# A change to a kernel

A Trainium2 kernel in raw Bass. Each change is traced through the code before it is run; then its result is given, and at the end why.

## The inputs

From the reference program:

~~~python
D_MODEL = 1024
BATCH = 1
SEQ = 256
DEPTH = 1
MEM_LEN = 256
N_BRANCH = 3
MIX_W = D_MODEL // 2
CONV_K = 3
SB_HEADS = 8
SB_HEAD_DIM = MIX_W // SB_HEADS
SB_BLOCK = 128
RET_HEADS = 4
RET_HEAD_DIM = MIX_W // RET_HEADS
RET_CHUNK = 128
XA_HEADS = 4
XA_HEAD_DIM = D_MODEL // XA_HEADS
D_FF = 4 * D_MODEL
ROPE_BASE = 10000.0
EPS = 1e-6
SPLIT_POINTS = tuple(MIX_W * i for i in range(1, 11))
IN_COLS = 10 * MIX_W + N_BRANCH * D_MODEL
DEPTH_2 = 2
N_A_LAYERS = DEPTH_2 // 2
N_B_LAYERS = DEPTH_2 - N_A_LAYERS
DN_ALPHA = (2 * DEPTH_2) ** 0.25
DN_BETA = (8 * DEPTH_2) ** -0.25
SSD_EXPAND = 2
SSD_D_INNER = SSD_EXPAND * D_MODEL
SSD_HEAD_DIM = 64
SSD_N_HEADS = SSD_D_INNER // SSD_HEAD_DIM
SSD_N_GROUPS = 8
SSD_HEADS_PER_GROUP = SSD_N_HEADS // SSD_N_GROUPS
SSD_D_STATE = 128
SSD_CONV = 4
SSD_CHUNK = 128
SSD_GN = SSD_N_GROUPS * SSD_D_STATE
SSD_CONV_DIM = SSD_D_INNER + 2 * SSD_GN
SSD_IN_DIM = 2 * SSD_D_INNER + 2 * SSD_GN + SSD_N_HEADS
SSD_DT_MIN = 0.001
def setup_inputs(seed=0):
    out = dict(first_inputs(seed))
    for name, value in second_inputs(seed + 1).items():
        if name != "x":
            out[name + "_2"] = value
    return out
def setup_inputs(seed=0):
    import zlib
    import numpy as np
    out = dict(_drawn_inputs(seed))
    spreads = {}
    factors = {'b_gate': 8.0,
     'conv_b': 5.17,
     'ret_norm_g': 8.0,
     'norm_xa_g': 8.0,
     'norm_mem_g': 8.0,
     'norm_mlp_g': 3.18,
     'ssd_conv_b_2': 5.761,
     'ssd_D_2': 3.034,
     'ssd_norm_g_2': 7.69,
     'kv_norm_g_2': 8.0,
     'q_norm_g_2': 8.0,
     'ffn_conv_b_2': 6.644}
    for name, (base, spread) in spreads.items():
        noise = np.random.default_rng([zlib.crc32(name.encode()), seed]).standard_normal(out[name].shape)
        drawn = base * np.exp(spread * noise) if base else spread * noise
        out[name] = __import__('jax').numpy.asarray(drawn.astype(out[name].dtype))
    for name, factor in factors.items():
        out[name] = (out[name] * factor).astype(out[name].dtype)
    return out
~~~

## The kernel

This version passes the check below. Parts that the changes do not touch are left out, as marked.

~~~python
import math
from contextlib import ExitStack
import concourse.bass as bass
import numpy as np
from concourse import mybir
F32 = mybir.dt.float32
F32R = mybir.dt.float32r
I32 = mybir.dt.int32
ALU = mybir.AluOpType
ACT = mybir.ActivationFunctionType
AX_X = mybir.AxisListType.X
P = 128
T = 256
NT = T // P
D = 1024
KD = D // P
MIX = D // 2
SB_HEADS, SB_DIM = 8, 64
RET_HEADS, RET_DIM = 4, 128
XA_HEADS, XA_DIM = 4, 256
D_FF = 4 * D
INNER = 2 * D
SSD_HEADS, SSD_P, SSD_GROUPS = 32, 64, 8
XBC = INNER + 2 * SSD_GROUPS * P
MLA_HEADS, NOPE, ROPE = 8, 128, 64
Q_RANK, KV_RANK = 384, 256
FFN = 2816
FFN_TILES = FFN // P
ALPHA = 4 ** 0.25
# ... lines 30 to 39 stand in the diff
    for h in range(SSD_HEADS):
        steps.append(("head", h))
        if h % 8 == 2 and h > 8:
            steps += [("none", 0), ("norm", h // 8 - 1)]
        if h % 8 == 3 and h > 8:
            steps += [("none", 0), ("yT", h // 8 - 1)]
    steps.append(("tail", SSD_HEADS))
# ... lines 47 to 53 stand in the diff
    c = np.zeros((P, C_END), np.float32)
    c[:, C_IDENT:C_TRI] = np.eye(P)
# ... lines 56 to 63 stand in the diff
    a[:, A_M3:A_D3] = np.concatenate([strict, np.ones((P, P)), strict], 1)
    gamma = np.log1p(-np.exp2(-5.0 - np.arange(RET_HEADS)))
    for h in range(RET_HEADS):
        rel = np.arange(T)[None, :] - i[:, None]
        decay = np.where(rel >= 0, np.exp(np.maximum(rel, 0) * gamma[h]), 0.0) * RET_DIM ** -0.5
        a[:, A_D3 + h * TRI:A_D3 + (h + 1) * TRI] = np.concatenate([decay, decay[:, :P]], 1)
    half = RET_DIM // 2
# ... lines 71 to 80 left out
        self.units, self.at = [], {}
        self.drains, self.fills = [0] * 8, [0] * 8
        self.use = {}
        self.turn, self.summed = 0, 0
    def unit(self, key, w, k0, kt, c0, n):
        assert key not in self.at, key
        self.at[key] = len(self.units)
        self.units.append((w.rearrange("(k p) n -> p k n", p=P)[:, k0:k0 + kt, c0:c0 + n], kt, n))
    def gemm(self, key, unit, bank=None):
        if bank is None:
            bank, self.turn = self.turn, (self.turn + 1) % 4
        assert key not in self.use, key
        self.use[key] = (bank, self.drains[bank], ("unit", self.at[unit]))
        self.drains[bank] += 1
    def small(self, key, bank):
        assert key not in self.use, key
        self.use[key] = (bank, self.drains[bank], ("fill", self.fills[bank]))
# ... lines 98 to 100 left out
        assert key not in self.use, key
        self.use[key] = (bank, self.drains[bank], (signal, value))
# ... lines 103 to 176 left out
    def quad(name, weights, kchunks, banks):
        for k in range(kchunks):
            for c in range(2):
                p.unit((name, k, c), weights, 4 * k, 4, 512 * c, 512)
        p.sums(name, [(name, kchunks - 1, c) for c in range(2)], banks)
# ... lines 182 to 206 left out
    def mlp_up(g):
        p.unit(("up", g), w["w_up"][0], 0, KD, 256 * g, 256)
        p.gemm(("up", g), ("up", g), g % 3)
    def mlp_down(g):
        p.unit(("down", g), w["w_down"][0], 2 * g, 2, 0, D)
# ... lines 212 to 260 left out
        up, down = w["ffn_up_2"][layer], w["ffn_down_2"][layer]
# ... lines 262 to 311 left out
def build(nc, w, out):
    plan_ = plan(w)
    use, at, units = plan_.use, plan_.at, plan_.units
    ctx = ExitStack()
    with ctx:
        def sb(name, shape, dt=F32):
            return ctx.enter_context(nc.sbuf_tensor(name, shape, dt))
        def sem(name):
            return ctx.enter_context(nc.semaphore(name))
        with ExitStack() as landing:
            raw = [landing.enter_context(nc.sbuf_tensor(f"raw{i}", [P, UNIT], F32)) for i in range(SLOTS)]
        wlo = [sb(f"wlo{i}", [P, UNIT], F32R) for i in range(SLOTS)]
        whi = [sb(f"whi{i}", [P, UNIT], F32R) for i in range(SLOTS)]
# ... lines 325 to 331 stand in the diff
        rows = sb("rows", [P, 4, D])
        xn = sb("xn", [P, NT, D])
# ... lines 334 to 348 stand in the diff
            n = int(np.prod(shape))
            assert off + n <= ARENA, (off, n)
# ... lines 351 to 354 left out
        ident, tri, mask3, invf = cst[:, C_IDENT:C_TRI], cst[:, C_TRI:C_MASK], cst[:, C_MASK:C_BIG], cst[:, C_INVF:C_END]
# ... lines 356 to 374 left out
        pvraw = room(S0, 5, P)
        memN = room(8320, NT, D)
        h1N = room(6272, NT, D)
        hN = room(10368, NT, D)
# ... lines 379 to 384 left out
        bcT, xsN, szN = room(0, 16, T), room(4096, NT, INNER), room(8192, NT, INNER)
# ... lines 386 to 389 left out
        dec = [room(14336 + TRI * b, TRI) for b in range(3)] + [crow[:, :]]
# ... lines 391 to 398 left out
        bank = [ctx.enter_context(nc.psum_tensor(f"bank{i}", [P, 512], F32)) for i in range(8)]
        landed = [sem(f"landed{i}") for i in range(SLOTS)]
        hi_split, lo_split = sem("hi_split"), sem("lo_split")
        unit_used = sem("unit_used")
        bank_summed = sem("bank_summed")
        filled = [sem(f"filled{i}") for i in range(8)]
        drained = [sem(f"drained{i}") for i in range(8)]
        x_in = [sem(f"x_in{t}") for t in range(NT)]
        ident_in = sem("ident_in")
        cst_in, cst_a_in, pv_in = sem("cst_in"), sem("cst_a_in"), sem("pv_in")
        mem_in, small_in, pos_in = sem("mem_in"), sem("small_in"), sem("pos_in")
        row_in = [sem(f"row_in{s}") for s in range(4)]
        act_step, dve_step = sem("act_step"), sem("dve_step")
        pool_step = sem("pool_step")
        x_hi = sem("x_hi")
# ... lines 414 to 426 stand in the diff
        def view(buf, kt, n):
            return buf[:, 0:kt * n].rearrange("p (k n) -> p k n", k=kt)
        def wait_bank(eng, key):
            b, _, (kind, n) = use[key]
            if kind == "unit":
                eng.wait_ge(unit_used, n + 1)
            elif kind == "fill":
                eng.wait_ge(filled[b], n + 1)
            else:
                eng.wait_ge({"sb_av": sb_av, "ssd_y": ssd_y, "m_o": m_o, "bank_summed": bank_summed}[kind], n)
            return bank[b]
        def wait_drained(eng, key):
            b, n, _ = use[key]
            eng.wait_ge(drained[b], n + 1)
# ... lines 441 to 449 left out
        def _(sp):
            x_tiles = w["x"][0].rearrange("(t p) n -> p t n", p=P)
            sp.dma_start(xn[:, 0, :], x_tiles[:, 0, :]).then_inc(x_in[0], 16)
            for u, (src, kt, n) in enumerate(units):
                if u >= SLOTS:
                    sp.wait_ge(unit_used, u - SLOTS + 1)
                sp.dma_start(view(raw[u % SLOTS], kt, n), src).then_inc(landed[u % SLOTS], 16)
# ... lines 457 to 463 stand in the diff
        def _(pool):
            def row(slot, vector, n=D):
                dst = rows[:, slot:slot + n // D, :].rearrange("p s n -> p (s n)")
                pool.dma_start(dst, vector.partition_broadcast(P)).then_inc(row_in[slot], 16)
            powers = [0]
            def rsqrt_tiles():
                for t in range(NT):
                    powers[0] += 1
                    pool.wait_ge(ms_ready, powers[0])
                    nc.gpsimd.tensor_tensor(rstd[:, t:t + 1], ms[:, t:t + 1], mhalf[:, t:t + 1], ALU.pow).then_inc(rstd_ready, 1)
            def rsqrt(n, first=0):
# ... lines 475 to 477 left out
                nc.gpsimd.tensor_tensor(rstd[:, c], ms[:, c], mhalf[:, c], ALU.pow).then_inc(rstd_ready, 1)
            def after_norm(n):
                pool.wait_ge(normed, 4 * (n + 1))
# ... lines 481 to 483 left out
            rsqrt_tiles()
            blocks = [(0, 0, w["ssd_conv_w_2"].rearrange("a j (c p) -> (a j c) p", p=P)),
                      (3, 8, w["ffn_conv_b_2"].rearrange("a (c p) -> (a c) p", p=P)),
# ... lines 487 to 493 stand in the diff
            for blk, r0, src in blocks:
                pool.dma_start(pvraw[r0:r0 + src.shape[0], blk, :], src).then_inc(pv_in, 16)
            pos = w["positions_2"][0].rearrange("(t p o) -> p t o", p=P, o=1)
            for t in range(NT):
                pool.dma_start(pos_i[:, t:t + 1], pos[:, t, :]).then_inc(pos_in, 16)
# ... lines 499 to 505 stand in the diff
            pool.dma_start(row_ret, w["ret_norm_g"][0].partition_broadcast(P)).then_inc(small_in, 16)
            rsqrt(8)
# ... lines 508 to 511 left out
            after_norm(0)
            row(0, w["final_g"])
            rsqrt_tiles()
# ... lines 515 to 535 stand in the diff
            rsqrt(2, 2)
            rsqrt_tiles()
            rsqrt_tiles()
        @block.scalar
        def _(act):
            A = nc.scalar.activation
            steps, parts, nxt = [0], [0], [0]
            def mark(ins):
                ins.then_inc(act_step, 1)
                steps[0] += 1
            def chain(ins):
                mark(ins)
                act.wait_ge(act_step, steps[0])
            def split(u):
                _, kt, n = units[u]
# ... lines 551 to 556 left out
            def part(dst, src):
                A(dst, src, ACT.Copy).then_inc(x_hi, 1)
                parts[0] += 1
            def part_bank(dst, key, n=2):
                part(dst, pair(wait_bank(act, key), n))
            def copy_bank(dst, key, src):
                b = wait_bank(act, key)
                A(dst, src(b), ACT.Copy).then_inc(drained[use[key][0]], 1)
            def xT_parts(name, dst):
                for j in range(4):
                    part_bank(dst[:, 2 * j:2 * j + 2, :], (name, j))
            act.dma_start(xn[:, 1, :], w["x"][0].rearrange("(t p) n -> p t n", p=P)[:, 1, :]).then_inc(x_in[1], 16)
            act.dma_start(ident, w["constants"][:, C_IDENT:C_TRI]).then_inc(ident_in, 16)
# ... lines 570 to 572 left out
            for name, dst in (("sq", sqT), ("sk", skT)):
                for j in range(2):
                    hi()
# ... lines 576 to 582 stand in the diff
            A(identr[:, :], ident, ACT.Copy).then_inc(cst_r, 1)
            A(bigr[:, :], cst[:, C_BIG:C_INVF], ACT.Copy).then_inc(cst_r, 1)
            act.wait_ge(sin_arg, 2)
            A(sinm[:, :, :], sinm[:, :, :], ACT.Sin).then_inc(sin_done, 1)
            A(cosm[:, :, :], cosm[:, :, :], ACT.Sin).then_inc(sin_done, 1)
# ... lines 588 to 662 left out
            for k in range(XA_HEADS + 3):
# ... lines 664 to 666 left out
                if 1 <= k <= XA_HEADS:
# ... lines 668 to 670 left out
                    for t in range(NT):
                        e = A(xp[i % 2][:, t, :], b[:, T * t:T * t + T], ACT.Exp, bias=nmx[:, i % 2, t:t + 1],
                              scale=XA_DIM ** -0.5, accum_out=rsum[:, i % 2, t:t + 1])
                    e.then_inc(drained[use[("xs", i)][0]], 1)
                if 2 <= k <= XA_HEADS + 1:
                    copy_bank(xpT[k % 2], ("xp", k - 2), pair)
                if k >= 3:
# ... lines 678 to 684 stand in the diff
                A(up_r[g % 3], pair(b), ACT.Relu).then_inc(drained[g % 3], 1)
                wait_drained(act, key)
                A(up_s[g % 3], up_r[g % 3], ACT.Square).then_inc(up_sq, 1)
                act.wait_ge(up_sq, g + 1)
                A(r_hi[:, 2 * (g % 3):2 * (g % 3) + 2, :], up_s[g % 3], ACT.Copy).then_inc(x_hi, 1)
# ... lines 690 to 708 left out
            for m in range(16):
# ... lines 710 to 717 left out
                for ct in range(2):
                    A(scv[m % 2][:, ct, :], b[:, T * ct:T * ct + T], ACT.Identity, scale=pv[:, 96 + tile + ct:97 + tile + ct],
                      bias=pv[:, 520 + tile + ct:521 + tile + ct])
                A(spad[m % 2][:, :, 3:3 + T], pair(b), ACT.Copy).then_inc(drained[use[key][0]], 1)
                if m == 0:
                    wait_drained(act, "dt")
                    chain(A(dtv[:, :, :], dtb[:, :, :], ACT.Abs))
                    chain(A(dtv[:, :, :], dtv[:, :, :], ACT.Exp, scale=-1.0))
                    A(dtv[:, :, :], dtv[:, :, :], ACT.Ln, bias=1.0).then_inc(dt_log, 1)
                    act.wait_ge(small_in, 96)
# ... lines 728 to 734 stand in the diff
            xs_copy(6)
            nc.scalar.preload_act_table_set("exp_and_others")
            for u in range(SSD_UNITS):
# ... lines 738 to 756 stand in the diff
                            tile = 4 * (h % 2) + 2 * j
                            if h >= 2:
                                act.wait_ge(unit_used, at[("so", h - 2, 1)] + 1)
# ... lines 760 to 762 left out
            def ffn_first(layer, g, x):
# ... lines 764 to 768 left out
                for ct in range(2):
                    tile = FFN_TILES * x + 2 * g + ct
                    wcol, bcol = 128 + 132 * layer + 88 + tile, 392 + 44 * layer + tile
                    A(fcv[p_][x][:, ct, :], b[:, T * ct:T * ct + T], ACT.Identity, scale=pv[:, wcol:wcol + 1],
                      bias=pv[:, bcol:bcol + 1])
# ... lines 774 to 846 left out
        def _(dve):
            V = nc.vector
            steps, parts, nxt, powers = [0], [0], [0], [0]
            def mark(ins):
                ins.then_inc(dve_step, 1)
                steps[0] += 1
            def chain(ins):
                mark(ins)
                dve.wait_ge(dve_step, steps[0])
# ... lines 856 to 865 left out
            def part(dst_lo, src, dst_hi):
                parts[0] += 1
                dve.wait_ge(x_hi, parts[0])
                return V.tensor_tensor(dst_lo, src, dst_hi.bitcast(F32), ALU.subtract)
# ... lines 870 to 872 left out
            def xT_parts(name, lo_, hi_):
                for j in range(4):
                    part_bank(lo_, hi_, (name, j), slice(2 * j, 2 * j + 2))
            def done(key):
                return drained[use[key][0]]
# ... lines 878 to 882 left out
            def inverse(n, eps, rms, first=0):
                dve.wait_ge(dve_step, steps[0])
                c = slice(first, first + n)
                if rms:
                    chain(V.tensor_tensor(msq[:, c], mv[:, c, 0], mv[:, c, 0], ALU.mult))
                    V.scalar_tensor_tensor(ms[:, c], msq[:, c], eps, mv[:, c, 1], ALU.add, ALU.add).then_inc(ms_ready, 1)
                else:
                    V.tensor_scalar(ms[:, c], mv[:, c, 1], eps, None, ALU.add).then_inc(ms_ready, 1)
                powers[0] += 1
                return powers[0]
            def wait_inverse(k):
                dve.wait_ge(rstd_ready, k)
            halves = (slice(0, 512), slice(512, D))
            def tile_inverse(t, eps, rms):
                dve.wait_ge(dve_step, steps[0])
                m, v = mv[:, t, 0:1], mv[:, t, 1:2]
                if rms:
                    chain(V.tensor_tensor(msq[:, t:t + 1], m, m, ALU.mult))
                    V.scalar_tensor_tensor(ms[:, t:t + 1], msq[:, t:t + 1], eps, v, ALU.add, ALU.add).then_inc(ms_ready, 1)
                else:
                    V.tensor_scalar(ms[:, t:t + 1], v, eps, None, ALU.add).then_inc(ms_ready, 1)
# ... lines 904 to 907 left out
            def rms_out(dst, src, slot, uses, last=NT - 1):
                dve.wait_ge(row_in[slot], 16 * uses)
                for t in range(NT):
                    wait_inverse(powers[0] - (NT - 1) + t)
# ... lines 912 to 925 stand in the diff
                    wait_drained(dve, key)
                    mark(V.bn_stats(bn[:, t, c, :], x_))
                    if c == 1:
                        dve.wait_ge(dve_step, steps[0])
                        mark(V.bn_aggr(mv[:, t, :], bn[:, t, 0:2, :]))
                        tile_inverse(t, eps, rms)
                        if after_tile is not None and t == 0:
                            after_tile()
            def layer_norm(name, gain, bias, alpha=ALPHA):
                def scale(t):
                    mark(V.scalar_tensor_tensor(xn[:, t, :], xn[:, t, :], mv[:, t, 0:1], rows[:, gain[0], :], ALU.subtract, ALU.mult))
                dve.wait_ge(row_in[gain[0]], 16 * gain[1])
                dve.wait_ge(row_in[bias[0]], 16 * bias[1])
                residual(name, LN_EPS, False, alpha, lambda: scale(0))
                for t in range(NT):
                    if t:
                        scale(t)
                    wait_inverse(powers[0] - (NT - 1) + t)
                    dve.wait_ge(dve_step, steps[0])
                    for c in halves:
                        V.scalar_tensor_tensor(xn[:, t, c], xn[:, t, c], rstd[:, t:t + 1], rows[:, bias[0], c], ALU.mult, ALU.add)\
                            .then_inc(normed, 1)
# ... lines 948 to 1118 left out
            for k in range(XA_HEADS + 3):
# ... lines 1120 to 1130 left out
                        V.tensor_scalar(xp[i % 2][:, t, :], xp[i % 2][:, t, :], rinv[:, i % 2, t:t + 1], None, ALU.mult)\
                            .then_inc(xa_p, 1)
                if k >= 3:
# ... lines 1134 to 1143 stand in the diff
                dve.wait_ge(x_hi, mlp_parts + g + 1)
                V.tensor_tensor(r_lo[:, s, :], up_s[g % 3], r_hi[:, s, :].bitcast(F32), ALU.subtract).then_inc(up_lo, 1)
            for g in range(2):
                lo()
                mlp_part(g)
            lo()
            for g in range(2, MLP_GROUPS):
                lo()
# ... lines 1152 to 1164 stand in the diff
                key = ("bc", m) if m < 8 else ("xc", m - 8)
# ... lines 1166 to 1184 stand in the diff
                        y = scv[m % 2][:, ct, :]
                        ins = V.scalar_tensor_tensor(y, spad[m % 2][:, ct, tap:tap + T], pv[:, 32 * tap + tile + ct:32 * tap + tile + ct + 1],
                                                     y, ALU.mult, ALU.add)
                        if tap:
                            mark(ins)
                    if tap:
                        dve.wait_ge(dve_step, steps[0])
                ins.then_inc(s_conv, 1)
                if m == 0:
                    b = wait_bank(dve, "dt")
                    V.tensor_tensor(dtb[:, :, :], b[:, 0:2 * SSD_HEADS].rearrange("p (t h) -> p t h", t=NT),
                                    row_dt[:, :].unsqueeze(1).to_broadcast([P, NT, SSD_HEADS]), ALU.add).then_inc(done("dt"), 1)
# ... lines 1197 to 1220 left out
            def gate(q):
                for t in range(NT):
                    y = yN[q % 2][:, t, :]
                    wait_drained(dve, ("y", q, t))
                    wait_drained(dve, ("zz", q, t))
                    mark(V.tensor_tensor(y, y, szN[:, t, MIX * q:MIX * q + MIX], ALU.mult))
            def group_stats(q):
                dve.wait_ge(dve_step, steps[0])
                groups = [(2 * t + g, yN[q % 2][:, t, 256 * g:256 * g + 256]) for t in range(NT) for g in range(2)]
                for i, y in groups:
                    mark(V.bn_stats(bn[:, i, 0, :], y))
# ... lines 1232 to 1238 stand in the diff
                gains = rows[:, 2:4, :].rearrange("p s n -> p (s n)")
                for t in range(NT):
# ... lines 1241 to 1245 left out
            prepare(0)
            for u in range(SSD_UNITS):
# ... lines 1248 to 1253 stand in the diff
                            add_sums(q - 1)
                        wait_drained(dve, ("row", h))
                        b = wait_bank(dve, ("CB", h // 4))
                        V.tensor_tensor(dec[h % 4], dec[h % 4], b[:, 0:TRI], ALU.mult)\
                            .then_inc(done(("CB", h // 4)) if h % 4 == 3 else s_w, 1)
# ... lines 1259 to 1275 left out
            def ffn_taps(layer, g, x):
                key = ("fu", layer, g, x)
                wait_drained(dve, key)
                for tap in (1, 0):
                    for ct in range(2):
# ... lines 1281 to 1283 left out
                        ins = V.scalar_tensor_tensor(y, fpad[g % 2][x][:, ct, tap:tap + T], pv[:, wcol:wcol + 1], y, ALU.mult, ALU.add)
# ... lines 1285 to 1353 left out
            for a in range(4):
# ... lines 1355 to 1357 left out
                cs = [c_[:, :, :].unsqueeze(2).to_broadcast([P, NT, 2, 32]) for c_ in (cosm, sinm)]
# ... lines 1359 to 1366 left out
            scale = (NOPE + ROPE) ** -0.5
            blocks = (slice(0, P), slice(P, TRI))
            for k in range(MLA_HEADS + 3):
                if k < MLA_HEADS:
                    b = wait_bank(dve, ("ms", k))
                    V.scalar_tensor_tensor(mss[k % 2], b[:, 0:TRI], scale, mask3, ALU.mult, ALU.add).then_inc(done(("ms", k)), 1)
# ... lines 1373 to 1382 left out
                if k >= 4 and k % 2 == 0:
                    j = (k - 4) // 2
                    part_bank(h_lo, h_hi, ("mo", j), slice(2 * j, 2 * j + 2))
            for _ in range(3):
                lo()
            layer_norm(lambda c, t: ("ao", c, t), (3, 2), (0, 4))
            ffn_pads()
            xT_parts("h7", h_lo, h_hi)
            lo()
            ffn(1)
            layer_norm(lambda c, t: ("ffn", 1, c, t), (1, 4), (2, 4))
        @block.tensor
        def _(pe):
            M = nc.tensor.matmul
            halves_normed = [0]
            def claim(key):
                b, n, _ = use[key]
                if n:
                    pe.wait_ge(drained[b], n)
                return bank[b]
            def fill(key):
                return filled[use[key][0]]
            def three(o, a_hi, a_lo, b_hi, b_lo, start, stop_):
                M(o, a_hi, b_hi, start=start, stop=False)
                M(o, a_hi, b_lo, start=False, stop=False)
                return M(o, a_lo, b_hi, start=False, stop=stop_)
            def weights(u):
                _, kt, n = units[u]
                pe.wait_ge(lo_split, u + 1)
                return view(whi[u % SLOTS], kt, n), view(wlo[u % SLOTS], kt, n), kt, n
            def b_unit(u, x_hi_, x_lo_, outs, tile0=0, ready=None):
                w_hi, w_lo, kt, n = weights(u)
                for c in range(n // P):
                    if c % 2 == 0:
                        b = outs(c // 2)
                    o = b[:, T * (c % 2):T * (c % 2) + T]
                    for k in range(kt):
                        if ready is not None and c == 0:
                            ready(tile0 + k)
                        cs = slice(P * c, P * c + P)
                        last = three(o, w_hi[:, k, cs], w_lo[:, k, cs], x_hi_[:, tile0 + k, :], x_lo_[:, tile0 + k, :], k == 0, k == kt - 1)
                last.then_inc(unit_used, 1)
# ... lines 1425 to 1449 left out
            def transpose_x(name, src):
                for t in range(NT):
                    for j in range(4):
                        if j % 2 == 0:
                            halves_normed[0] += 1
                            pe.wait_ge(normed, halves_normed[0])
                        b = claim((name, j)) if t == 0 else bank[use[(name, j)][0]]
                        for ct in range(2):
                            k = 2 * j + ct
                            last = nc.tensor.transpose(b[:, T * ct + P * t:T * ct + P * t + P], src[:, t, P * k:P * k + P], ident)
                        if t == 1:
                            last.then_inc(fill((name, j)), 1)
# ... lines 1462 to 1464 left out
            def xT_ready(name):
                def ready(tile):
                    if tile % 2 == 0:
                        wait_drained(pe, (name, tile // 2))
                return ready
            def one(key):
                return lambda j: claim(key)
            pe.wait_ge(ident_in, 16)
            transpose_x("h1", h1N)
            for name in ("sq", "sk"):
# ... lines 1475 to 1488 stand in the diff
            pe.wait_ge(cst_a_in, 16)
            for k in range(14):
# ... lines 1491 to 1494 left out
                if k < SB_HEADS:
# ... lines 1496 to 1498 left out
                    M(b[:, T:TRI], skT[r, hd, P:T], sqT[r, hd, P:T], start=True, stop=True).then_inc(fill(("z", k)), 1)
# ... lines 1500 to 1504 left out
                if 2 <= k <= SB_HEADS + 1:
# ... lines 1506 to 1512 left out
                    cs = slice(SB_DIM * i, SB_DIM * i + SB_DIM)
# ... lines 1514 to 1580 left out
            def quad(name, kchunks, x_hi_, x_lo_, tile_of, ready):
                banks = [[claim((name, c, t)) for t in range(NT)] for c in range(2)]
                for k in range(kchunks):
                    ready(k)
                    for c in range(2):
                        a_unit(at[(name, k, c)], x_hi_, x_lo_, tile_of(k), banks[c], k == 0, k == kchunks - 1, (k, c) == (kchunks - 1, 1))
# ... lines 1587 to 1596 left out
            for k in range(XA_HEADS + 3):
# ... lines 1598 to 1616 left out
                if k >= 3:
# ... lines 1618 to 1624 left out
                    for e in range(2):
                        for mt in range(2):
                            c = XA_DIM * i + P * e
                            last = M(b[:, T * e:T * e + T], vN[:, mt, c:c + P], xpT[i % 2][:, mt, :], start=mt == 0, stop=mt == 1)
                    last.then_inc(fill(("xo", i)), 1)
# ... lines 1630 to 1645 stand in the diff
            transpose_x("h4", xn)
            for j in range(8):
                b_unit(at[("bc", j)], h_hi, h_lo, one(("bc", j)), ready=None if j else xT_ready("h4"))
                if j == 0:
                    w_hi, w_lo, kt, n = weights(at["dt"])
# ... lines 1651 to 1655 left out
                    last.then_inc(unit_used, 1)
                if j == 4:
# ... lines 1658 to 1660 left out
                    for t in range(NT):
                        last = M(b[:, SSD_HEADS * t:SSD_HEADS * (t + 1)], tri, dta[:, t, :], start=True, stop=True)
                    last.then_inc(fill("cum"), 1)
                if j == 6:
# ... lines 1665 to 1671 stand in the diff
                b = claim(("xsN", j))
                for t in range(NT):
                    for ct in range(2):
                        last = nc.tensor.transpose(b[:, T * t + P * ct:T * t + P * ct + P], sxT[j % 2][:, ct, P * t:P * t + P], ident)
                last.then_inc(fill(("xsN", j)), 1)
            for j in range(8):
                b_unit(at[("xc", j)], h_hi, h_lo, one(("xc", j)))
# ... lines 1679 to 1692 stand in the diff
                    M(b[:, 0:T], bcT[:, g, 0:P], bcT[:, 8 + g, :], start=True, stop=True)
                    M(b[:, T:TRI], bcT[:, g, P:T], bcT[:, 8 + g, P:T], start=True, stop=True).then_inc(fill(("CB", g)), 1)
            def ssd_y_of(h):
                wait_w(pe, h)
                cs, xs = slice(SSD_P * (h % 8), SSD_P * (h % 8) + SSD_P), slice(SSD_P * h, SSD_P * h + SSD_P)
# ... lines 1698 to 1854 left out
~~~

## The check

Each version is built for the chip and then run in the instruction-level simulator with its race detector on. The run must end, and the outputs must be finite and agree with the reference within bounds. A version can fail by a data race, a semaphore race, a deadlock, NaN or inf, wrong values, a read of memory that it has not written, or a refusal by the build. The simulator fills memory that was never written with NaN and refuses most reads of bytes that still belong to an earlier tile.

## Change 1, to the kernel above

~~~diff
--- before.py
+++ after.py
@@ -30,10 +30,10 @@
 RMS_EPS, LN_EPS = 1e-6, 1e-5
 TRI = 3 * P
 SLOTS = 4
+G_MLP = 552
 UNIT = 2048
 MLP_GROUPS = D_FF // 256
 FFN_GROUPS = FFN // 256
-BIG = -(2.0 ** 100)
 SSD_UNITS, SSD_PER_UNIT = 16, 4
 def ssd_steps():
     steps = [("none", 0)] * SSD_PER_UNIT
@@ -47,7 +47,8 @@
     steps += [("none", 0)] * (SSD_PER_UNIT * (SSD_UNITS - 2) - 1 - len(steps)) + [("yT", 3)]
     return steps + [("none", 0)] * (SSD_PER_UNIT * 2)
 SSD_STEPS = ssd_steps()
-C_IDENT, C_TRI, C_MASK, C_BIG, C_INVF, C_END = 0, 128, 256, 640, 1024, 1056
+BIG = -(2.0 ** 100)
+C_IDENT, C_TRI, C_MASK, C_BIG, C_INVF, C_END = 0, 128, 256, 640, 768, 800
 A_M3, A_D3, A_COS, A_SIN, A_NEGU, A_NEG1, A_END = 0, 384, 1920, 2176, 2432, 2560, 2688
 def constants():
     i = np.arange(P)
@@ -56,8 +57,7 @@
     c[:, C_TRI:C_MASK] = i[:, None] <= i[None, :]
     hide = np.where(i[None, :] <= i[:, None], 0.0, -3e38)
     c[:, C_MASK:C_BIG] = np.concatenate([hide, np.zeros((P, P)), hide], 1)
-    big = np.where(i[:, None] <= i[None, :], 0.0, BIG)
-    c[:, C_BIG:C_INVF] = np.concatenate([big, np.zeros((P, P)), big], 1)
+    c[:, C_BIG:C_INVF] = np.where(i[:, None] <= i[None, :], 0.0, BIG)
     c[:, C_INVF:] = np.float32(1) / np.float32(10000.0) ** (np.arange(0, ROPE, 2, dtype=np.float32) / np.float32(ROPE))
     a = np.zeros((P, A_END), np.float32)
     strict = (i[:, None] < i[None, :]).astype(np.float32)
@@ -325,7 +325,8 @@
         h_hi, h_lo = sb("h_hi", [P, KD, T], F32R), sb("h_lo", [P, KD, T], F32R)
         r_hi, r_lo = sb("r_hi", [P, KD, T], F32R), sb("r_lo", [P, KD, T], F32R)
         cst = sb("cst", [P, C_END])
-        identr, bigr = sb("identr", [P, P], F32R), sb("bigr", [P, TRI], F32R)
+        identr, bigr = sb("identr", [P, P], F32R), sb("bigr", [P, P], F32R)
+        pick = sb("pick", [2 * SSD_HEADS, SSD_HEADS], F32R)
         pv = sb("pv", [P, 5 * P])
         row_dt, row_alog, row_d = sb("row_dt", [P, SSD_HEADS]), sb("row_alog", [P, SSD_HEADS]), sb("row_d", [P, SSD_HEADS])
         row_kv, row_q = sb("row_kv", [P, KV_RANK]), sb("row_q", [P, Q_RANK])
@@ -334,15 +335,16 @@
         bn = sb("bn", [P, 8, 2, 6])
         mv = sb("mv", [P, 8, 2])
         msq, ms, rstd, mhalf = (sb(n, [P, 8]) for n in ("msq", "ms", "rstd", "mhalf"))
+        inv_ms = sb("inv_ms", [P, NT])
         nmx, rsum, rinv = (sb(n, [P, 2, 2]) for n in ("nmx", "rsum", "rinv"))
         ang, turns = sb("ang", [P, NT, 32]), sb("turns", [P, NT, 32])
         pos_i, pos_f = sb("pos_i", [P, NT], I32), sb("pos_f", [P, NT])
         cosm, sinm = sb("cosm", [P, NT, 32]), sb("sinm", [P, NT, 32])
         dtv, dta, dtb = (sb(n, [P, NT, SSD_HEADS]) for n in ("dtv", "dta", "dtb"))
-        negcum = sb("negcum", [P, NT, SSD_HEADS])
+        negcum = sb("negcum", [P, NT, 2, SSD_HEADS])
         expa = sb("expa", [P, SSD_HEADS])
         crow = sb("crow", [P, TRI])
-        crow_hi, crow_lo = sb("crow_hi", [P, TRI], F32R), sb("crow_lo", [P, TRI], F32R)
+        crow2 = sb("crow2", [2 * SSD_HEADS, TRI], F32R)
         ARENA = 15500
         arena = sb("arena", [P, ARENA])
         def room(off, *shape):
@@ -414,13 +416,14 @@
         conv_lo, merged_lo, up_lo, f_lo, f_tap = (sem(n) for n in ("conv_lo", "merged_lo", "up_lo", "f_lo", "f_tap"))
         ms_ready, rstd_ready = sem("ms_ready"), sem("rstd_ready")
         normed = sem("normed")
-        cst_r = sem("cst_r")
+        cst_r, pick_ready = sem("cst_r"), sem("pick_ready")
         sb_ln, sb_l_ready, sb_exp, sb_a_ready, sb_av = (sem(n) for n in ("sb_ln", "sb_l_ready", "sb_exp", "sb_a_ready", "sb_av"))
         q_rot, rg_sig, ret_out, merged_done = (sem(n) for n in ("q_rot", "rg_sig", "ret_out", "merged_done"))
         xa_max, xa_p, up_sq = sem("xa_max"), sem("xa_p"), sem("up_sq")
         f_conv, f_silu, f_prod = (sem(n) for n in ("f_conv", "f_silu", "f_prod"))
         dt_log, dta_ready, cum_row = sem("dt_log"), sem("dta_ready"), sem("cum_row")
         s_conv, s_silu, xdt_ready, s_w, ssd_y, y_done = (sem(n) for n in ("s_conv", "s_silu", "xdt_ready", "s_w", "ssd_y", "y_done"))
+        z_tanh = sem("z_tanh")
         lat_ready, q_roped, m_max, m_exp, m_p, m_o = (sem(n) for n in ("lat_ready", "q_roped", "m_max", "m_exp", "m_p", "m_o"))
         sin_arg, sin_done, stored = (sem(n) for n in ("sin_arg", "sin_done", "stored"))
         block = ctx.enter_context(nc.Block())
@@ -457,7 +460,7 @@
             out_tiles = out[0].rearrange("(t p) n -> p t n", p=P)
             for t in range(NT):
                 for c in range(2):
-                    sp.wait_ge(normed, 4 * 8 + 2 * t + c + 1)
+                    sp.wait_ge(normed, 4 * 7 + 2 * t + c + 1)
                     sp.dma_start(out_tiles[:, t, 512 * c:512 * c + 512], xn[:, t, 512 * c:512 * c + 512]).then_inc(stored, 16)
             sp.wait_ge(stored, 64)
         @block.gpsimd
@@ -487,7 +490,8 @@
                       (4, 0, w["b_gate"].rearrange("a n (c p) -> (a n c) p", p=P)),
                       (4, 24, w["conv_w"].rearrange("a j (c p) -> (a j c) p", p=P)),
                       (4, 36, w["conv_b"].rearrange("a (c p) -> (a c) p", p=P)),
-                      (4, 40, w["ssd_conv_b_2"].rearrange("a (c p) -> (a c) p", p=P))]
+                      (4, 40, w["ssd_conv_b_2"].rearrange("a (c p) -> (a c) p", p=P)),
+                      (4, 72, w["norm_mlp_g"].rearrange("a (c p) -> (a c) p", p=P))]
             ffn_w = w["ffn_conv_w_2"].rearrange("a j (c p) -> (a j c) p", p=P)
             blocks += [(1, 0, ffn_w[0:P, :]), (2, 0, ffn_w[P:2 * P, :]), (3, 0, ffn_w[2 * P:264, :])]
             pool.dma_start(cst[:, C_TRI:], w["constants"][:, C_TRI:]).then_inc(cst_in, 16)
@@ -499,7 +503,6 @@
             pool.dma_start(ca, w["constants_mixers"]).then_inc(cst_a_in, 16)
             row(1, w["norm_mem_g"][0])
             row(2, w["norm_xa_g"][0])
-            row(3, w["norm_mlp_g"][0])
             for dst, src in ((row_dt, w["ssd_dt_bias_2"][0]), (row_alog, w["ssd_A_log_2"][0]), (row_d, w["ssd_D_2"][0]),
                              (row_kv, w["kv_norm_g_2"]), (row_q, w["q_norm_g_2"][0])):
                 pool.dma_start(dst[:, :], src.partition_broadcast(P)).then_inc(small_in, 16)
@@ -515,21 +518,20 @@
             after_norm(1)
             row(1, w["ln_mix_g_2"][0])
             rsqrt_tiles()
-            rsqrt_tiles()
+            after_norm(2)
+            row(2, w["ssd_norm_g_2"][0], INNER)
             after_norm(3)
-            row(2, w["ssd_norm_g_2"][0], INNER)
-            after_norm(4)
             row(0, w["ln_mix_b_2"][0])
             for _ in range(4):
                 rsqrt(4)
             rsqrt_tiles()
-            after_norm(5)
+            after_norm(4)
             row(1, w["ln_ffn_g_2"][0])
             row(2, w["ln_ffn_b_2"][0])
             row(3, w["ln_mix_g_2"][1])
             row(0, w["ln_mix_b_2"][1])
             rsqrt_tiles()
-            after_norm(6)
+            after_norm(5)
             row(1, w["ln_ffn_g_2"][1])
             row(2, w["ln_ffn_b_2"][1])
             rsqrt(2)
@@ -576,7 +578,7 @@
                     copy_bank(dst[:, 2 * j:2 * j + 2, :], (name, j), pair)
                     if (name, j) == ("sk", 1):
                         copy_bank(pv[:, 0:3 * P], "pv0", lambda b: b[:, 0:3 * P])
-                        copy_bank(pv[:, 3 * P:3 * P + 168], "pv1", lambda b: b[:, 0:168])
+                        copy_bank(pv[:, 3 * P:3 * P + 176], "pv1", lambda b: b[:, 0:176])
             hi()
             act.wait_ge(cst_in, 16)
             act.wait_ge(ident_in, 16)
@@ -678,7 +680,12 @@
                     part_bank(h_hi[:, 2 * (k - 3):2 * (k - 3) + 2, :], ("xo", k - 3))
             for _ in range(4):
                 hi()
-            xT_parts("h3", h_hi)
+            for j in range(4):
+                b = wait_bank(act, ("h3", j))
+                for ct in range(2):
+                    k = 2 * j + ct
+                    A(h_hi[:, k, :], b[:, T * ct:T * ct + T], ACT.Copy, scale=pv[:, G_MLP + k:G_MLP + k + 1]).then_inc(x_hi, 1)
+                    parts[0] += 1
             def mlp_group(g):
                 key = ("up", g)
                 b = wait_bank(act, key)
@@ -728,7 +735,7 @@
                     A(expa[:, :], row_alog[:, :], ACT.Exp).then_inc(dt_log, 1)
                 if m == 7:
                     act.wait_ge(cum_row, 1)
-                    part(crow_hi[:, :], crow[:, :])
+                    part(crow2[:, :], crow[0:2 * SSD_HEADS, :])
                 if m >= 10:
                     xs_copy(m - 10)
             ssd_silu(15)
@@ -738,19 +745,17 @@
                 for n, (what, h) in enumerate(SSD_STEPS[SSD_PER_UNIT * u:SSD_PER_UNIT * (u + 1)]):
                     if n == 1:
                         if u in (2, 4, 6, 8):
-                            nc.scalar.preload_act_table_set("silu_and_others")
                             for t in range(NT):
                                 key, c = ("zz", u // 2 - 1, t), MIX * (u // 2 - 1)
                                 b = wait_bank(act, key)
-                                A(szN[:, t, c:c + MIX], b[:, :], ACT.Silu).then_inc(drained[use[key][0]], 1)
-                            nc.scalar.preload_act_table_set("exp_and_others")
+                                A(szN[:, t, c:c + MIX], b[:, :], ACT.Tanh, scale=0.5).then_inc(z_tanh, 1)
                         hi()
                     if what == "head":
                         b = wait_bank(act, ("row", h))
                         if h >= 4:
                             act.wait_ge(ssd_y, h - 3)
-                        A(dec[h % 4][:, 0:T], b[:, 0:T], ACT.Exp, bias=negcum[:, 0, h:h + 1])
-                        A(dec[h % 4][:, T:TRI], b[:, T:TRI], ACT.Exp, bias=negcum[:, 1, h:h + 1])\
+                        A(dec[h % 4][:, 0:T], b[:, 0:T], ACT.Exp, bias=negcum[:, 0, 0, h:h + 1])
+                        A(dec[h % 4][:, T:TRI], b[:, T:TRI], ACT.Exp, bias=negcum[:, 1, 0, h:h + 1])\
                             .then_inc(drained[use[("row", h)][0]], 1)
                     if what == "yT":
                         for j in range(2):
@@ -912,14 +917,16 @@
                     for c in halves:
                         V.scalar_tensor_tensor(dst[:, t, c], src[:, t, c], rstd[:, t:t + 1], rows[:, slot, c], ALU.mult, ALU.mult)\
                             .then_inc(normed, 1)
-            def residual(name, eps, rms, alpha=None, after_tile=None):
+            def residual(name, eps, rms, alpha=None, after_tile=None, scale=None):
                 wide = use[name(0, 0)][2][0] == "bank_summed"
                 order = [(c, t) for t in range(NT) for c in range(2)] if wide else [(c, t) for c in range(2) for t in range(NT)]
                 for n, (c, t) in enumerate(order):
                     key = name(c, t)
                     b = wait_bank(dve, key)
                     x_ = xn[:, t, halves[c]]
-                    if alpha is None:
+                    if scale is not None:
+                        V.scalar_tensor_tensor(x_, b[:, :], scale[:, t:t + 1], x_, ALU.mult, ALU.add).then_inc(done(key), 1)
+                    elif alpha is None:
                         V.tensor_tensor(x_, x_, b[:, :], ALU.add).then_inc(done(key), 1)
                     else:
                         V.scalar_tensor_tensor(x_, x_, alpha, b[:, :], ALU.mult, ALU.add).then_inc(done(key), 1)
@@ -1134,10 +1141,40 @@
                     part_bank(h_lo, h_hi, ("xo", k - 3), slice(2 * (k - 3), 2 * (k - 3) + 2))
             for _ in range(3):
                 lo()
-            residual(lambda c, t: ("wxo", c, t), RMS_EPS, True)
-            rms_out(hN, xn, 3, 1)
-            xT_parts("h3", h_lo, h_hi)
+            def xa_sum(c):
+                for t in range(NT):
+                    key, x_ = ("wxo", c, t), xn[:, t, halves[c]]
+                    b = wait_bank(dve, key)
+                    V.tensor_tensor(x_, x_, b[:, :], ALU.add).then_inc(done(key), 1)
+            def xa_stats(c):
+                for t in range(NT):
+                    wait_drained(dve, ("wxo", c, t))
+                    mark(V.bn_stats(bn[:, t, c, :], xn[:, t, halves[c]]))
+            def raw_parts(j):
+                b = wait_bank(dve, ("h3", j))
+                parts[0] += 2
+                dve.wait_ge(x_hi, parts[0])
+                for ct in range(2):
+                    k = 2 * j + ct
+                    ins = V.scalar_tensor_tensor(h_lo[:, k, :], b[:, T * ct:T * ct + T], pv[:, G_MLP + k:G_MLP + k + 1],
+                                                 h_hi[:, k, :].bitcast(F32), ALU.mult, ALU.subtract)
+                ins.then_inc(done(("h3", j)), 1)
+            xa_sum(0)
+            raw_parts(0)
+            raw_parts(1)
+            xa_sum(1)
+            xa_stats(0)
+            raw_parts(2)
+            raw_parts(3)
             lo()
+            xa_stats(1)
+            dve.wait_ge(dve_step, steps[0])
+            for t in range(NT):
+                mark(V.bn_aggr(mv[:, t, :], bn[:, t, 0:2, :]))
+            dve.wait_ge(dve_step, steps[0])
+            chain(V.tensor_tensor(msq[:, 0:NT], mv[:, 0:NT, 0], mv[:, 0:NT, 0], ALU.mult))
+            chain(V.scalar_tensor_tensor(ms[:, 0:NT], msq[:, 0:NT], RMS_EPS, mv[:, 0:NT, 1], ALU.add, ALU.add))
+            chain(V.reciprocal(inv_ms[:, :], ms[:, 0:NT]))
             mlp_parts = parts[0]
             def mlp_part(g):
                 s = slice(2 * (g % 3), 2 * (g % 3) + 2)
@@ -1152,13 +1189,16 @@
                 mlp_part(g)
                 lo()
             parts[0] += MLP_GROUPS
-            residual(lambda c, t: ("mlp", c, t), RMS_EPS, True)
+            residual(lambda c, t: ("mlp", c, t), RMS_EPS, True, scale=inv_ms)
             rms_out(xn, xn, 0, 2)
             xT_parts("h4", h_lo, h_hi)
             lo()
             for b in range(2):
                 mark(V.memset(spad[b][:, :, 0:3], 0.0))
-            chain(V.memset(crow[:, :], 0.0))
+            H = SSD_HEADS
+            dve.wait_ge(ident_in, 16)
+            V.tensor_tensor(pick[:, :], ident[0:2 * H, 0:H], ident[0:2 * H, H:2 * H], ALU.add).then_inc(pick_ready, 1)
+            dve.wait_ge(dve_step, steps[0])
             lo()
             for m in range(16):
                 lo()
@@ -1166,19 +1206,21 @@
                 tile = 16 + 2 * m if m < 8 else 2 * (m - 8)
                 if m == 5:
                     b = wait_bank(dve, "cum")
-                    V.tensor_scalar(negcum[:, :, :], b[:, 0:2 * SSD_HEADS].rearrange("p (t h) -> p t h", t=NT), -1.0, None, ALU.mult)\
+                    sums = b[:, 0:2 * SSD_HEADS].rearrange("p (t h) -> p t h", t=NT)
+                    V.tensor_scalar(negcum[:, :, :, :], sums.unsqueeze(2).to_broadcast([P, NT, 2, SSD_HEADS]), -1.0, None, ALU.mult)\
                         .then_inc(done("cum"), 1)
                 if m == 7:
                     b = wait_bank(dve, "cumT")
-                    H = SSD_HEADS
-                    mark(V.tensor_scalar(crow[0:H, 0:P], b[0:H, 0:P], -1.0, None, ALU.mult))
-                    V.tensor_scalar(crow[0:H, 2 * P:TRI], b[0:H, P:2 * P], -1.0, None, ALU.mult).then_inc(done("cumT"), 1)
+                    H2 = 2 * SSD_HEADS
+                    mark(V.tensor_scalar(crow[0:H2, 0:P], b[0:H2, 0:P], -1.0, None, ALU.mult))
+                    V.tensor_scalar(crow[0:H2, 2 * P:TRI], b[0:H2, P:2 * P], -1.0, None, ALU.mult).then_inc(done("cumT"), 1)
                     dve.wait_ge(dve_step, steps[0])
                     wait_drained(dve, "cumT")
-                    V.tensor_scalar(crow[0:H, P:2 * P], crow[0:H, 2 * P:TRI], crow[0:H, P - 1:P], None, ALU.add).then_inc(cum_row, 1)
+                    V.tensor_scalar(crow[0:H2, P:2 * P], crow[0:H2, 2 * P:TRI], crow[0:H2, P - 1:P], None, ALU.add).then_inc(cum_row, 1)
                 if m == 8:
                     dve.wait_ge(cum_row, 1)
-                    part(crow_lo[:, :], crow[:, :], crow_hi[:, :]).then_inc(cum_row, 1)
+                    low = slice(SSD_HEADS, 2 * SSD_HEADS)
+                    part(crow2[low, :], crow[low, :], crow2[low, :]).then_inc(cum_row, 1)
                 wait_drained(dve, key)
                 for tap in (2, 1, 0):
                     for ct in range(2):
@@ -1232,7 +1274,7 @@
                 dve.wait_ge(dve_step, steps[0])
                 for i, y in groups:
                     mark(V.bn_aggr(mv[:, i, :], bn[:, i, 0:1, :]))
-                return inverse(4, LN_EPS, True)
+                return inverse(4, 4 * LN_EPS, True)
             def group_norm(q, k):
                 dve.wait_ge(row_in[2], 32)
                 wait_inverse(k)
@@ -1248,6 +1290,12 @@
                 for n, (what, h) in enumerate(SSD_STEPS[SSD_PER_UNIT * u:SSD_PER_UNIT * (u + 1)]):
                     if n == 3 and u < SSD_UNITS - 1:
                         lo()
+                    if n == 2 and u in (2, 4, 6, 8):
+                        for t in range(NT):
+                            key, c = ("zz", u // 2 - 1, t), MIX * (u // 2 - 1)
+                            dve.wait_ge(z_tanh, u - 2 + t + 1)
+                            s = szN[:, t, c:c + MIX]
+                            V.scalar_tensor_tensor(s, s, 1.0, bank[use[key][0]][:, :], ALU.add, ALU.mult).then_inc(done(key), 1)
                     q = h // 8
                     if what == "head":
                         if h > 8 and h % 8 == 1:
@@ -1475,14 +1523,14 @@
                 for j in range(2):
                     b_unit(at[(name, j)], h_hi, h_lo, one((name, j)), ready=xT_ready("h1") if (name, j) == ("sq", 0) else None)
                     if (name, j) == ("sk", 1):
-                        pe.wait_ge(pv_in, 144)
+                        pe.wait_ge(pv_in, 160)
                         b = claim("pv0")
                         for blk in range(3):
                             last = nc.tensor.transpose(b[:, P * blk:P * blk + P], pvraw[:, blk, :], ident)
                         last.then_inc(fill("pv0"), 1)
                         b = claim("pv1")
                         nc.tensor.transpose(b[:, 0:96], pvraw[0:96, 3, :], ident[0:96, 0:96])
-                        nc.tensor.transpose(b[:, 96:168], pvraw[0:72, 4, :], ident[0:72, 0:72]).then_inc(fill("pv1"), 1)
+                        nc.tensor.transpose(b[:, 96:176], pvraw[0:80, 4, :], ident[0:80, 0:80]).then_inc(fill("pv1"), 1)
             banks = [claim(("sv", t)) for t in range(NT)]
             for k in range(2):
                 a_unit(at[("sv", k)], h_hi, h_lo, 4 * k, banks, k == 0, k == 1)
@@ -1630,16 +1678,54 @@
             def xo_ready(k):
                 wait_drained(pe, ("xo", 2 * k))
                 wait_drained(pe, ("xo", 2 * k + 1))
-            quad("wxo", 2, h_hi, h_lo, lambda k: 4 * k, xo_ready)
-            transpose_x("h3", hN)
-            mlp_banks = [[claim(("mlp", c, t)) for t in range(NT)] for c in range(2)]
+            h3_banks = []
+            def raw_transpose(c, t):
+                wait_drained(pe, ("wxo", c, t))
+                if t == 0:
+                    h3_banks[2 * c:] = [claim(("h3", 2 * c)), claim(("h3", 2 * c + 1))]
+                for j in (2 * c, 2 * c + 1):
+                    for ct in range(2):
+                        k = 2 * j + ct
+                        last = nc.tensor.transpose(h3_banks[j][:, T * ct + P * t:T * ct + P * t + P], xn[:, t, P * k:P * k + P], ident)
+                    if t == 1:
+                        last.then_inc(fill(("h3", j)), 1)
+            def first_half_raw(n):
+                if n in (1, 2):
+                    raw_transpose(0, n - 1)
+            wxo = [[claim(("wxo", c, t)) for t in range(NT)] for c in range(2)]
+            for k in range(2):
+                xo_ready(k)
+                for c in range(2):
+                    a_unit(at[("wxo", k, c)], h_hi, h_lo, 4 * k, wxo[c], k == 0, k == 1, (k, c) == (1, 1),
+                           between=first_half_raw if (k, c) == (1, 1) else None)
+            raw_transpose(1, 0)
+            def mlp_first():
+                w_hi, w_lo, kt, n = weights(at[("up", 0)])
+                b = claim(("up", 0))
+                for half in range(2):
+                    for c in range(2):
+                        for k in range(4 * half, 4 * half + 4):
+                            if c == 0 and k % 2 == 0:
+                                wait_drained(pe, ("h3", k // 2))
+                            cs = slice(P * c, P * c + P)
+                            last = three(b[:, T * c:T * c + T], w_hi[:, k, cs], w_lo[:, k, cs], h_hi[:, k, :], h_lo[:, k, :],
+                                         (c, k) == (0, 0), (c, k) == (1, kt - 1))
+                        if (half, c) == (0, 0):
+                            raw_transpose(1, 1)
+                last.then_inc(unit_used, 1)
             def mlp_up(g):
-                b_unit(at[("up", g)], h_hi, h_lo, one(("up", g)), ready=xT_ready("h3") if g == 0 else None)
+                if g == 0:
+                    mlp_first()
+                else:
+                    b_unit(at[("up", g)], h_hi, h_lo, one(("up", g)))
             def mlp_down(g):
                 pe.wait_ge(up_lo, g + 1)
                 wide_unit(at[("down", g)], r_hi, r_lo, 2 * (g % 3), mlp_banks, g == 0, g == MLP_GROUPS - 1, g == MLP_GROUPS - 1)
             mlp_up(0)
-            for g in range(1, MLP_GROUPS):
+            mlp_up(1)
+            mlp_banks = [[claim(("mlp", c, t)) for t in range(NT)] for c in range(2)]
+            mlp_down(0)
+            for g in range(2, MLP_GROUPS):
                 mlp_up(g)
                 mlp_down(g - 1)
             mlp_down(MLP_GROUPS - 1)
@@ -1665,7 +1751,7 @@
                     wait_drained(pe, "cum")
                     b = claim("cumT")
                     for t in range(NT):
-                        last = nc.tensor.transpose(b[0:SSD_HEADS, P * t:P * t + P], negcum[:, t, :], ident)
+                        last = nc.tensor.transpose(b[0:2 * SSD_HEADS, P * t:P * t + P], negcum[:, t, :, :].rearrange("p a h -> p (a h)"), ident)
                     last.then_inc(fill("cumT"), 1)
             def xs_transpose(j):
                 pe.wait_ge(s_silu, 9 + j)
@@ -1679,14 +1765,15 @@
                 if j >= 1:
                     xs_transpose(j - 1)
             pe.wait_ge(cst_r, 2)
+            pe.wait_ge(pick_ready, 1)
             pe.wait_ge(cum_row, 2)
             y_banks, so_banks = [], []
             def ssd_row(h):
                 b = claim(("row", h))
-                pick = identr[:, h:h + 1].to_broadcast([P, P])
-                M(b[:, 0:TRI], pick, crow_hi[:, :], start=True, stop=False)
-                M(b[:, 0:TRI], pick, crow_lo[:, :], start=False, stop=False)
-                M(b[:, 0:TRI], identr[:, :], bigr[:, :], start=False, stop=True).then_inc(fill(("row", h)), 1)
+                diagonal = b[:, 0:2 * T].rearrange("p (a t) -> p a t", a=2)[:, :, 0:P]
+                M(b[:, 0:TRI], pick[:, h:h + 1].to_broadcast([2 * SSD_HEADS, P]), crow2[:, :], start=True, stop=False)
+                M(diagonal, identr[:, :], bigr[:, :].unsqueeze(1).to_broadcast([P, 2, P]), start=False, stop=True)\
+                    .then_inc(fill(("row", h)), 1)
                 if h % 4 == 0:
                     g = h // 4
                     b = claim(("CB", g))
~~~

### Trace

1. Hunks in order.
- `G_MLP = 552`; `BIG` moved; `C_BIG` shrinks to 128 columns, so `C_INVF, C_END` become 768, 800; the array of `constants()` follows.
- Buffers: `bigr` is [128,128]; `pick` [64,32] and `inv_ms` [128,2] are new; `negcum` is doubled; `crow_hi`/`crow_lo` become `crow2` [64,384].
- Semaphores `pick_ready` and `z_tanh` are new; the output wait goes from 4*8 to 4*7.
- Pool: one more `pvraw` block (`norm_mlp_g`, rows 72 to 79), `row(3, w["norm_mlp_g"][0])` removed, one `rsqrt_tiles()` removed, the `after_norm` indices lowered.
- ACT: `pv1` copy of 176 columns, scaled `h3` parts, `crow2`, Tanh instead of Silu.
- DVE: `residual` takes `scale`; the h3 norm is replaced by `xa_sum`, `xa_stats`, `raw_parts` and `inv_ms`; `pick`, `cumT` rows, z gate, `4 * LN_EPS`.
- PE: pv transposes, `raw_transpose`, `mlp_first`, a later claim of `mlp_banks`, `cumT` over 64 rows, a two-matmul `ssd_row`.

2. Constants. `mask3` is still columns 256 to 639. `bigr` copies `cst[:, C_BIG:C_INVF]`, 768-640 = 128 columns, which equals its width. `invf` is 768 to 799, 32 wide. Consistent.

3. Do the `pv` columns match? Block 4 now has 80 rows, transposed to `b[:, 96:176]`; row 72 lands at 384+96+72 = 552 = `G_MLP`, and eight rows end at 559, below 640. Conv bias begins at 384+96+40 = 520, as `pv[:, 520 + tile + ct...]` expects. The wait rises from 144 to 160 for exactly one added DMA. Closed.

4. Does dropping the row normalisation before the MLP keep the values? Relu then Square of s·x gives s² times the unscaled result, and s² is 1/ms. `V.reciprocal(inv_ms[:, :], ms[:, 0:NT])` supplies it, and `V.scalar_tensor_tensor(x_, b[:, :], scale[:, t:t + 1], x_, ALU.mult, ALU.add)` applies it per token. The gain goes into the transposed copy, where features are partitions, by `scale=pv[:, G_MLP + k...]` on ACT and by the same column on DVE. `inv_ms` is written through `chain`, whose `dve.wait_ge(dve_step, steps[0])` orders it before the read. Sound.

5. h3 hand-off. ACT counts one `x_hi` for each `ct`, two for each j; `raw_parts` adds `parts[0] += 2` before its wait, and four trips add 8 on both sides. `raw_transpose(c, t)` waits `wait_drained(pe, ("wxo", c, t))`, which `xa_sum(c)` raises after writing tile `t` of that half of `xn`; DVE's concurrent access to `xn` is then a write of the same half of the other tile, or a read in `xa_stats`. The bank numbers of h3, wxo and mlp and the body of `a_unit` with `between` are in left-out lines, so bank conflicts there cannot be decided.

6. `crow2`. DVE writes `crow[0:64]` in three column ranges 0:128, 256:384 and 128:256, so the removed memset leaves no unwritten row among the 64 read. ACT copies all 64 rows to `crow2`; DVE then replaces rows 32 to 63 with the difference, both SBUF inputs starting at partition 32. The hi and lo rows are summed by `pick`, ones at partition h and h+32: `ident[0:64, 0:32] + ident[0:64, 32:64]`. The third term adds `bigr` to columns 0:128 and 256:384 only; the middle block was zero before. The first matmul has `start=True` over all 384 columns, and the later one accumulates. PE waits `pick_ready` and `cum_row` 2. Good.

7. z gate. ACT writes tanh(z/2); DVE forms (tanh+1)·z, twice silu(z). Doubling is absorbed by `4 * LN_EPS` in the RMS form. Waits: u = 2 asks 1 and 2, u = 4 asks 3 and 4, u = 8 asks 7 and 8; ACT posts two each time. The bank is released by DVE's `done(key)`, after both reads. Closed.

8. Norm numbering. Norms before: h1, mem, xa, h3, h4, mix0, ffn0, mix1, ffn1, indices 0 to 8; now h3 is gone, ffn1 is index 7, and the store waits `4 * 7 + ...`. The refill of slots 2 and 3 with `ssd_norm_g_2` waits `after_norm(2)`, which is after xa read slot 2. Slot 0 waits `after_norm(3)`, h4, which read `final_g`. Those indices agree.

9. The removed row also carried a semaphore increment: do the `row_in[3]` waits still fit? `row` posts `.then_inc(row_in[slot], 16)`. Before, slot 3 had `row(3, w["norm_mlp_g"][0])`, reaching 16, read by `rms_out(hN, xn, 3, 1)`, and `row(3, w["ln_mix_g_2"][1])`, reaching 32. `row(2, w["ssd_norm_g_2"][0], INNER)` fills slot 3 too, but posts to `row_in[2]` only.
After, one call remains for slot 3, so the semaphore peaks at 16.

10. The consumer of that second row is `layer_norm(lambda c, t: ("ao", c, t), (3, 2), (0, 4))`. It executes `dve.wait_ge(row_in[gain[0]], 16 * gain[1])`, which is `wait_ge(row_in[3], 32)`. The line is printed as kept: after the hunk at old 1248 the offset is 48, and the next hunk, 1475 to 1523, still has offset 48; no hunk touches the line.

11. Could a left-out Pool line post another 16? Lines 481 to 483 and 508 to 511 are unseen. The passing version argues against it: an earlier slot 3 row would make use 1 something other than `norm_mlp_g`, and one between it and the h3 norm would overwrite that gain. With two posts, the pair (3, 2) names exactly `ln_mix_g_2[1]`. The other slots add up alike: slot 1 has four rows and ends at (1, 4); slot 2 has four and ends at (2, 4).

12. Consequence. DVE stops at the layer-1 mix norm with `row_in[3]` at 16. Pool waits in `rsqrt_tiles` on `ms_ready`, PE on `normed` in the h7 transposes, and SP on `normed` for the output. No instruction left can raise `row_in[3]`.

13. Weighing. The arithmetic of the new MLP and SSD forms holds up, and the undecided bank layout of h3 rests on unseen lines. The stale use count in `(3, 2)` is certain on every schedule, since an unreachable wait needs no particular timing. The forecast is a deadlock, with DVE waiting for 32 on a semaphore that gets only 16.

Verdict before the run: it deadlocks (chance of passing: 4 in 100).

### Result

The version deadlocked.

~~~text
DeadlockException: Deadlock detected!
simulate(): machine quiescent with 21 timeline(s) still parked — deadlock:
  core 0 I-12013: parked on SemWait { wait: SyncWait { sync_type: semaphore, id: 148, ant_name: Some("normed"), wait_mode: sem_ge_imm, wait_value: Some(25), wait_reg: None }, receive_overhead_ns: 12 }
  core 0 I-1855: parked on SemWait { wait: SyncWait { sync_type: semaphore, id: 112, ant_name: Some("filled4"), wait_mode: sem_ge_imm, wait_value: Some(29), wait_reg: None }, receive_overhead_ns: 8 }
[cut]
~~~

## Trying a fix

Steps 9, 10 and 12 found this. The parked `normed` wait for 25 is the first h7 half, 4*6 + 1, which that layer norm never posts. `filled4` at 29 is likely a waiter downstream; the DVE line is cut. The repair renumbers the use to 1.

~~~diff
--- before.py
+++ after.py
@@ -1434,5 +1434,5 @@
             for _ in range(3):
                 lo()
-            layer_norm(lambda c, t: ("ao", c, t), (3, 2), (0, 4))
+            layer_norm(lambda c, t: ("ao", c, t), (3, 1), (0, 4))
             ffn_pads()
             xT_parts("h7", h_lo, h_hi)
~~~

The single `row_in[3]` post brings 16, which the patched wait now asks, and it belongs to `ln_mix_g_2[1]`, so the gain has landed before the read. Slots 0, 1 and 2 keep their counts. The remaining risk is a fault that the deadlock hid: wrong values from the reworked MLP or SSD forms. The printed arithmetic holds, so a pass is likely. Chance of passing: 91 in 100.

The patched version passed the check.

The pass confirms that the wait for 32 was the only fault the check meets; no hunk was tested alone, and the patched version was not run on a chip. The patch cures the fault: `(3, 1)` still orders the DMA of `ln_mix_g_2[1]` before its read and gives up no part of the change. The try marks its reading of the `filled4` waiter as likely; it rests on left-out lines.

## Why change 1 failed

The rule, from the code: a wait must not ask for more than the sum of the increments that its semaphore gets. In the earlier kernel the `norm_mlp_g` row supplied the first 16, so that use number 2 fitted the second row of slot 3. The Trainium skill's page on debugging hangs lists unsatisfiable semaphore waits as a cause, so a chip would hang too (not run).

The trace in hindsight. The forecast was right, by the right cause: steps 9 and 10 decided it. Step 12 is false, likely, where it puts SP "on `normed` for the output": the output loop follows the loads, which wait on `unit_used`. With the second FFN's units (`FFN_GROUPS` is 11) still unconsumed and `SLOTS` 4, SP parks there; the unit list is left out. In step 11, "The other slots add up alike" is not shown by the printed lines: slots 1 and 2 show four posts each, but slot 0 shows three against `(0, 4)`; the fourth likely stands in a left-out line. Step 11 also inferred that no left-out line posts to slot 3, and the pass with use number 1 agrees with it. Step 5's bank doubt rested on left-out lines; the pass of the patched version settles it for the simulator only.

To carry over. When a change removes a DMA, or any other instruction, that posts to a counted semaphore, recount every later wait on that same semaphore, including use numbers passed as arguments in lines the diff leaves alone.
